# A change to a kernel

A Trainium2 kernel in raw Bass. Each change is traced through the code before it is run; then its result is given, and at the end why.

## The inputs

From the reference program:

~~~python
D_MODEL = 2048
BATCH = 1
SEQ = 512
DEPTH = 1
DEC_BATCH = 8
DEC_SEQ = 8
PAST_LEN = 2048
PAGE_SIZE = 128
D_MIX = D_MODEL
W_A = D_MIX // 2
W_B = D_MIX - W_A
HD_A = 128
H_A = W_A // HD_A
CHUNK = 128
H_B = 8
DV_B = W_B // H_B
DH_B = DV_B // 2
D_IN = 2 * W_A + 3 * W_B
D_FF = (11 * D_MODEL) // 4
CONV_W = 3
Q_BLOCK = 128
EPS = 1e-6
SPARE_NUM = 5
SPARE_DEN = 4
kernel_name = 'hymba_gmlp_diffattn_convffn_step'
_drawn_inputs = setup_inputs
def setup_inputs(seed: int = 0) -> dict:
    key = jax.random.key(seed)
    ks = jax.random.split(key, 26)
    n_pages = PAST_LEN // PAGE_SIZE
    n_phys = (DEC_BATCH * n_pages * SPARE_NUM) // SPARE_DEN
    f32 = jnp.float32
    nrm = lambda k, shape, s: jax.random.normal(k, shape, f32) * s
    gain = lambda k, n: 1.0 + 0.05 * jax.random.normal(k, (DEPTH, n), f32)
    perm = jax.random.permutation(ks[5], n_phys)[:DEC_BATCH * n_pages]
    return {
        'x_prompt': nrm(ks[0], (BATCH, SEQ, D_MODEL), 1.0),
        'x_sample': nrm(ks[1], (DEC_BATCH, DEC_SEQ, D_MODEL), 1.0),
        'cache_k': nrm(ks[2], (DEPTH, n_phys, PAGE_SIZE, H_B, DV_B), 1.0),
        'cache_v': nrm(ks[3], (DEPTH, n_phys, PAGE_SIZE, H_B, DV_B), 1.0),
        'state_conv': nrm(ks[4], (DEPTH, DEC_BATCH, CONV_W - 1, 2 * D_FF), 1.0),
        'page_table': perm.reshape(DEC_BATCH, n_pages).astype(jnp.int32),
        'g_pre_mix': gain(ks[6], D_MODEL),
        'w_in': nrm(ks[7], (DEPTH, D_MODEL, D_IN), D_MODEL ** -0.5),
        'g_v_a': 1.0 + 0.05 * jax.random.normal(ks[8], (DEPTH, H_A, HD_A), f32),
        'w_s': nrm(ks[9], (DEPTH, H_A, CHUNK, CHUNK), CHUNK ** -0.5),
        'b_s': 1.0 + 0.1 * jax.random.normal(ks[10], (DEPTH, H_A, CHUNK), f32),
        'lam_q1': nrm(ks[11], (DEPTH, DH_B), 0.1),
        'lam_k1': nrm(ks[12], (DEPTH, DH_B), 0.1),
        'lam_q2': nrm(ks[13], (DEPTH, DH_B), 0.1),
        'lam_k2': nrm(ks[14], (DEPTH, DH_B), 0.1),
        'g_subln': gain(ks[15], DV_B),
        'w_out': nrm(ks[16], (DEPTH, D_MIX, D_MODEL), D_MIX ** -0.5),
        'g_post_mix': gain(ks[17], D_MODEL),
        'g_pre_ffn': gain(ks[18], D_MODEL),
        'w_up': nrm(ks[19], (DEPTH, D_MODEL, 2 * D_FF), D_MODEL ** -0.5),
        'w_conv': nrm(ks[20], (DEPTH, CONV_W, 2 * D_FF), CONV_W ** -0.5),
        'b_conv': nrm(ks[21], (DEPTH, 2 * D_FF), 0.02),
        'w_down': nrm(ks[22], (DEPTH, D_FF, D_MODEL), D_FF ** -0.5),
        'g_post_ffn': gain(ks[23], D_MODEL),
    }
def setup_inputs(seed=0):
    import zlib
    import numpy as np
    out = dict(_drawn_inputs(seed))
    spreads = {}
    factors = {'b_conv': 3.502}
    for name, (base, spread) in spreads.items():
        noise = np.random.default_rng([zlib.crc32(name.encode()), seed]).standard_normal(out[name].shape)
        drawn = base * np.exp(spread * noise) if base else spread * noise
        out[name] = __import__('jax').numpy.asarray(drawn.astype(out[name].dtype))
    for name, factor in factors.items():
        out[name] = (out[name] * factor).astype(out[name].dtype)
    return out
~~~

## The kernel

This version passes the check below. Parts that the changes do not touch are left out, as marked.

~~~python
import numpy as np
import concourse.bass as bass
from concourse import mybir
P = 128
ALU = mybir.AluOpType
ACT = mybir.ActivationFunctionType
AX = mybir.AxisListType
F32 = mybir.dt.float32
F32R = mybir.dt.float32r
I32 = mybir.dt.int32
D = 2048
SEQ = 512
DB, DT = 8, 8
NS = DB * DT
T = SEQ + NS
TH = T // 2
KD = D // P
# ... lines 18 to 23 left out
KF = FF // P
GRP = 4
ROUNDS = KF // GRP
# ... lines 27 to 30 left out
UNIT = 1024
# ... lines 32 to 36 left out
OPS = 7
SLOTS = 3
A11, A12, A21, A22 = range(4)
O_A11, O_S1, O_S3, O_S2, O_A12, O_A22, O_S4 = range(OPS)
B12 = OPS
# ... lines 42 to 44 left out
FIRST_USE = ((0, A11), (0, A12), (0, A21), (0, A22), (1, A11), (1, A21), (1, A12), (1, A22))
U_END = U_FFN + 2 * KD
U_WIDE = U_OUT + 6
HM = KD // 2
MID0, LAST0 = 4, 7
MP = GRP // 2 * (LAST0 - MID0)
MW = MP * P
N_FIRST = HM * MID0
N_MID = OPS * HM
LAST_PARTS = ((0, 7), (7, 10), (10, 13), (13, 16))
IN_UNITS = 4 * (IN1 - IN0)
UNITS = U_FFN + 2 * 2 * KF + KF * KD // 8 + IN_UNITS
IN_N = IN1 - IN0
IN_OPS = OPS * IN_N
UP0 = 2
UP_RING = 4 + OPS * (KF - UP0)
UP_OPS = IN_OPS + 4 + UP_RING
PLAIN = (A11, A21, A12, A22)
# ... lines 63 to 86 left out
def seq(n, o):
    return 4 + OPS * (n - UP0) + ops_of(n).index(o)
# ... lines 89 to 92 left out
FIRST_ORDER = [(mm, r) for mm in range(HM) for r in range(MID0)]
LAST_ORDER = ([(0, mm, r) for r in range(LAST0, ROUNDS) for mm in range(2)]
              + [(0, mm, r) for mm in range(2, HM) for r in range(LAST0, ROUNDS)]
              + [(1, mm, r) for mm in range(HM) for r in range(LAST0, ROUNDS)])
DN_RAW = (A21, A11, A22, A12)
MID_AT = UP_OPS + N_FIRST
LAST_AT = MID_AT + N_MID
def mid_order(m):
    return EDGE_ORDER if m == HM - 1 else OP_ORDER
def mid_at(m, o):
    return MID_AT + OPS * m + mid_order(m).index(o)
def last_slot(k):
    return (k + KD - 7) % KD
def in_order(n):
    return EDGE_ORDER if n == IN0 else OP_ORDER
def in_seq(n, o):
    return OPS * (n - IN0) + in_order(n).index(o)
def ring(at_):
    return (at_ - IN_OPS - 4) % SLOTS
def first_last(mm):
    return UP_OPS + GRP * mm + GRP - 1
def last_last(half, mm):
    return LAST_AT + max(p for p, (a, b, _) in enumerate(LAST_ORDER) if (a, b) == (half, mm))
def down_unit(r, mm):
    return U_FFN + 4 + 24 * r + 16 + mm - (4 if r == ROUNDS - 1 else 0)
# ... lines 118 to 126 left out
def build(nc, xT, wstream, kpages, vpages, state, ptab, consts, lams, wsT, wblk, bs,
# ... lines 128 to 136 left out
    def sb(name, shape, dt=F32, at=None):
# ... lines 138 to 146 left out
        return nc.alloc_sbuf_tensor_at(name, shape, dt, offset=off)
    xh_at = top[0]
    xh = sb("xh", [P, KD, T], F32R)
    xl = sb("xl", [P, KD, T], F32R)
    wraw = sb("wraw", [P, RAW, UNIT])
    wh = sb("wh", [P, HL, UNIT], F32R)
    wl = sb("wl", [P, HL, UNIT], F32R)
# ... lines 154 to 166 left out
    t_hi = nc.alloc_sbuf_tensor_at("t_hi", [P, 4, HK, TH], F32R, offset=free0)
    t_sums = nc.alloc_sbuf_tensor_at("t_sums", [P, 4, HK, TH], F32, offset=a[0])
# ... lines 169 to 180 left out
    sq0 = nc.alloc_sbuf_tensor_at("sq0", [P, 2, 2, T], F32, offset=a[0] - 4 * T * 4)
    acc0 = nc.alloc_sbuf_tensor_at("acc0", [P, 2, T], F32, offset=a[0] + 2 * T * 4)
# ... lines 183 to 224 left out
    xo = nc.alloc_sbuf_tensor_at("xo", [P, 2, 2, KD, TH], F32R, offset=xh_at)
    places = [xh_at + q * 2 * HK * TH * 4 for q in range(4)] + [free0 + q * 2 * HK * TH * 4 for q in range(3)]
    ro = [places[q] for q in (0, 2, 3, 4, 1, 5, 6, 5)]
    reg = [nc.alloc_sbuf_tensor_at(f"reg{o}", [P, 2, HK, TH], F32R, offset=ro[o]) for o in range(OPS + 1)]
    raw_of = {o: nc.alloc_sbuf_tensor_at(f"opraw{o}", [P, HK, TH], F32, offset=ro[o] + HK * TH * 4)
              for o in (O_S1, O_S3, O_S2, O_A22)}
    w_at = xh_at + 2 * KD * T * 4
    def unit_at(name, q, dt):
        return nc.alloc_sbuf_tensor_at(name, [P, UNIT], dt, offset=w_at + q * UNIT * 4)
# ... lines 234 to 239 stand in the diff
    ia = [unit_at(f"ia{q}", (0, 6, 1, 2)[q], F32) for q in range(4)]
    ih = [unit_at(f"ih{q}", 3 + q, F32R) for q in range(SLOTS)]
    il = [unit_at(f"il{q}", 7 + q, F32R) for q in range(SLOTS)]
    assert RAW + 2 * HL == 10 and OPS % SLOTS == 1
# ... lines 244 to 251 left out
    wmore = sb("wmore", [P, 2, UNIT], at=d)
    assert d[1] <= mix_at and max(ro) + 2 * HK * TH * 4 <= mix_at
    early = nc.alloc_sbuf_tensor_at("early", [P, H - 1, T], F32, offset=free0)
    assert (H - 1) * T <= PSLOTS // 2 * H * P
    mix = nc.alloc_sbuf_tensor_at("mix", [P, KD, T], F32, offset=mix_at)
    f = [mix_at, 0]
    p1 = [nc.alloc_sbuf_tensor_at(f"p1_{i}", [P, TH], F32, offset=R_at + i * TH * 4) for i in range(2)]
# ... lines 259 to 267 left out
    y = nc.alloc_sbuf_tensor_at("y", [P, KD, T], F32, offset=free0)
    g = [free0 + KD * T * 4, 0]
    gq = nc.alloc_sbuf_tensor_at("gq", [P, 8, MP, TH], F32R, offset=g[0])
# ... lines 271 to 314 left out
    u_hi, u_lo, u_sum, u_used = (sem(x) for x in ("unit_hi", "unit_lo", "unit_sum", "unit_used"))
# ... lines 316 to 323 left out
    gd_landed = m_landed
    g_hi, g_lo = sem("g_hi"), sem("g_lo")
# ... lines 326 to 328 left out
    v, sc, pl, te, sy = nc.vector, nc.scalar, nc.gpsimd, nc.tensor, nc.sync
# ... lines 330 to 338 left out
    def w_split_hi(base, c, per=0, j=0):
# ... lines 340 to 342 left out
        sc.activation(wh[:, c % HL, :], wraw[:, c % RAW, :], ACT.Copy).then_inc(w_hi, 1)
# ... lines 344 to 347 left out
    def unit_mm(bank, base, c, hi, lo, k0, nk, first, last, col=0, per=0, j=0, k_sem=None):
# ... lines 349 to 362 left out
    def tile_mm(bank, base, c, per=0, j=0, k_sem=None):
        unit_mm(bank, base, c, xh, xl, 0, 8, True, False, per=per, j=j, k_sem=k_sem).then_inc(w_used, 1)
        unit_mm(bank, base, c + 1, xh, xl, 8, 8, False, True, per=per, j=j, k_sem=k_sem).then_inc(w_used, 1)
# ... lines 366 to 393 left out
    def view(half_k, half_t, k0, k1):
        return mix[:, HK * half_k + k0:HK * half_k + k1, TH * half_t:TH * (half_t + 1)]
    MID_SRC = {O_A11: A11, O_S1: A21, O_S3: A11, O_S2: A11, O_A12: A12, O_A22: A22, O_S4: A12}
# ... lines 397 to 399 left out
    def staged_at(o):
        j = 3 * STAGED.index(o)
        return [t[:, j:j + 3, :].rearrange("p k n -> p (k n)") for t in (xl, xh)]
    def mid_form(o, i):
# ... lines 404 to 407 left out
        return xl[:, k, cols], xh[:, k, cols]
# ... lines 409 to 437 left out
    def _(sp):
# ... lines 439 to 443 left out
        for q, (k0, k1) in enumerate(X_PARTS):
            sp.dma_start(xraw[:, k0:k1, :], xT[:, k0:k1, :]).then_inc(x_landed[q], 16)
# ... lines 446 to 471 left out
        in_load(IN0, A11)
        sp.wait_ge(w_lo, 8)
        in_load(IN0, A21)
        sp.wait_ge(w_used, 5)
        in_load(IN0, A22)
        in_load(IN0, A12)
        qk_store(0)
        for n in range(IN0, IN1):
            if n + 1 < IN1:
                sp.wait_ge(u_lo, in_seq(n, O_S1) + 1)
                in_load(n + 1, A21)
# ... lines 483 to 489 left out
            if n + 1 < IN1:
                sp.wait_ge(u_sum, 4 * (n - IN0) + 4)
                in_load(n + 1, A11)
                sp.wait_ge(u_lo, in_seq(n, O_A22) + 1)
                in_load(n + 1, A22)
                sp.wait_ge(u_lo, in_seq(n, O_S4) + 1)
                in_load(n + 1, A12)
# ... lines 497 to 500 left out
        sp.wait_ge(u_sum, 4 * (IN1 - IN0))
# ... lines 502 to 553 left out
        def raw_part(t, k0, k1, n0, n1):
            return xo[:, t, 1, k0:k1, n0:n1].bitcast(F32)
# ... lines 556 to 581 left out
        def up_load(p, role):
            u = row_of(up_unit(p, role))
            raw = ua if p else za
            sp.dma_start(raw[role][:], wstream[u * P:(u + 1) * P, :]).then_inc(u_landed[role], 16)
        sp.wait_ge(w_lo, U_END - 3)
        up_load(0, A11)
        sp.wait_ge(w_lo, U_END - 2)
        up_load(0, A12)
        sp.wait_ge(w_used, U_END - 3)
        up_load(0, A21)
        sp.wait_ge(w_used, U_END - 1)
        up_load(0, A22)
        sp.wait_ge(w_used, U_END)
        sp.wait_ge(u_hi, IN_OPS + 3)
        up_load(1, A11)
        up_load(1, A21)
# ... lines 598 to 600 left out
        up_load(1, A12)
        up_load(1, A22)
# ... lines 603 to 605 left out
        for role in PLAIN:
# ... lines 607 to 611 left out
        for n in range(UP0, KF):
            if n + 1 < KF:
                sp.wait_ge(u_lo, at(n, O_S1) + 1)
                up_load(n + 1, A21)
            g_store(n - 1 if n > UP0 else 0)
            if n + 1 < KF:
                sp.wait_ge(u_sum, 4 * IN_N + 4 * (n - UP0 + 1))
                up_load(n + 1, A11)
                sp.wait_ge(u_lo, at(n, O_A22) + 1)
                up_load(n + 1, A22)
                sp.wait_ge(u_lo, at(n, O_S4) + 1)
                up_load(n + 1, A12)
            if n == UP0:
                g_store(1)
        def g_load(r):
            sp.dma_start(xh[:, GRP * r:GRP * r + GRP, :].bitcast(F32), g_d[GRP * r:GRP * r + GRP].rearrange("k p n -> p k n")
                         ).then_inc(gd_landed[r], 16)
        def last_g_load(i):
            k0, k1 = LAST_PARTS[i]
            sp.dma_start(xh[:, last_slot(k0):last_slot(k0) + k1 - k0, :].bitcast(F32),
                         g_d[GRP * LAST0 + k0:GRP * LAST0 + k1].rearrange("k p n -> p k n")).then_inc(gd_landed[i], 16)
        def unit_load(q, r, mm):
            u = row_of(down_unit(r, mm))
            sp.dma_start(ua[DN_RAW[q % 4]][:], wstream[u * P:(u + 1) * P, :]).then_inc(u_landed[DN_RAW[q % 4]], 16)
        def first_unit_load(q):
            if q >= 4:
                sp.wait_ge(u_lo, UP_OPS + q - 3)
            elif DN_RAW[q] == A11:
                sp.wait_ge(u_sum, 4 * IN_N + 4 * (KF - UP0))
            else:
                sp.wait_ge(u_lo, at(KF - 1, {A21: O_S1, A22: O_A22, A12: O_S4}[DN_RAW[q]]) + 1)
            mm, r = FIRST_ORDER[q]
            unit_load(q, r, mm)
# ... lines 645 to 651 stand in the diff
                sp.wait_ge(u_lo, LAST_AT + p_ - 3)
            elif DN_RAW[p_] == A11:
                sp.wait_ge(u_sum, 4 * IN_N + 4 * (KF - UP0) + 4 * HM)
            else:
                sp.wait_ge(u_lo, mid_at(HM - 1, {A21: O_S1, A22: O_A22, A12: O_S4}[DN_RAW[p_]]) + 1)
            _, mm, r = LAST_ORDER[p_]
            unit_load(p_, r, mm)
# ... lines 659 to 667 left out
            for i, ap in enumerate(staged_at(o)):
                sp.dma_start(ap.bitcast(F32), form_d[STAGED.index(o), i]).then_inc(form_landed[STAGED.index(o)], 16)
        sp.wait_ge(g_stored[1], 16 * 8)
        sp.wait_ge(g_stored[0], 16 * 8)
        first_unit_load(0)
# ... lines 673 to 688 stand in the diff
        for c_ in range(2):
            for half in range(2):
                quarter_load(2 * c_ + half, c_, half)
        for q in range(7, N_FIRST):
            first_unit_load(q)
            if q == 14:
# ... lines 695 to 701 stand in the diff
            sp.wait_ge(u_lo, MID_AT - 3 + q)
            mid_load(0, role)
        sp.wait_ge(form_stored, 16 + 96)
        for q, o in enumerate(STAGED):
            sp.wait_ge(u_used, MID_AT - 3 + q)
            form_load(o)
# ... lines 708 to 717 stand in the diff
            mid_load(m + 1, A12)
        last_unit_load(0)
        sp.wait_ge(u_used, mid_at(HM - 1, O_A12) + 1)
        last_g_load(1)
        for p_ in range(1, 4):
            last_unit_load(p_)
        sp.wait_ge(u_used, mid_at(HM - 1, O_A22) + 1)
        last_g_load(2)
        sp.wait_ge(u_used, LAST_AT)
# ... lines 727 to 731 left out
        for p_ in range(4, len(LAST_ORDER)):
# ... lines 733 to 743 left out
    def _(act):
        def first_split_hi(u):
            act.wait_ge(w_landed[u % RAW], 16 * (u // RAW + 1))
            sc.activation(wh[:, u, :], wraw[:, u % RAW, :], ACT.Copy).then_inc(w_hi, 1)
        first_split_hi(0)
        act.wait_ge(c_landed, 16)
        def x_squares(k0, k1):
            for k in range(k0, k1):
# ... lines 752 to 755 left out
        def x_scale(k0, k1):
            for k in range(k0, k1):
                act.wait_ge(x_lo, k + 1)
                sc.activation(xraw[:, k, :], xraw[:, k, :], ACT.Copy, scale=cs[:, C_PRE + k:C_PRE + k + 1]
                              ).then_inc(x_scaled, 1)
        for q, (k0, k1) in enumerate(X_PARTS):
            act.wait_ge(x_landed[q], 16)
            for k in range(k0, k1):
                sc.activation(xh[:, k, :], xraw[:, k, :], ACT.Copy, scale=cs[:, C_PRE + k:C_PRE + k + 1]
# ... lines 765 to 781 left out
        def in_hi(n, o):
            q = in_seq(n, o)
            i = n - IN0
            if o == O_A11:
                act.wait_ge(u_landed[A11], 16 * i + 16)
            elif o == O_A12:
                act.wait_ge(u_landed[A12], 16 * i + 16)
            elif o == O_A22:
                act.wait_ge(u_landed[A22], 16 * i + 16)
            else:
                act.wait_ge(u_sum, 4 * i + {O_S3: 1, O_S1: 2, O_S2: 3, O_S4: 4}[o])
            if q < SLOTS:
                act.wait_ge(w_used, U_QK + 6 + q)
            else:
                act.wait_ge(u_used, q - SLOTS + 1)
            src = {O_A11: A11, O_S1: A21, O_S3: A11, O_S2: A11, O_A12: A12, O_A22: A22, O_S4: A12}[o]
            sc.activation(ih[q % SLOTS][:], ia[src][:], ACT.Copy).then_inc(u_hi, 1)
        def t_split_hi(o):
            act.wait_ge(t_sum, 4 if o in (O_S1, O_S3) else 8)
            for c_ in range(2):
                k0, k1 = 4 * c_, 4 * c_ + 4
                sc.activation(t_hi[:, T_FORM[o], k0:k1, :], t_sums[:, T_FORM[o], k0:k1, :], ACT.Copy
                              ).then_inc(t_hid, 1)
        def in_p1(n):
            act.wait_ge(u_used, in_seq(n, O_A11) + 1)
            wait_past(act, u2_done, n - IN0)
            sc.activation(ip1[:], prod(n, O_A11), ACT.Copy).then_inc(p1_done, 1)
        def sample_cols(h):
# ... lines 810 to 813 left out
            for z in range(2):
                o = 2 * DT * t + DT * z
                sc.activation(qst[t][DH * z:DH * z + DH, :, o:o + DT],
                              zt[t][0][DH * z:DH * z + DH, SEQ:T].rearrange("p (b n) -> p b n", b=DB),
                              ACT.Copy).then_inc(smp, 1)
            act.wait_ge(k_evac, h + 1)
            sc.activation(kns[:, :, h, :], zt[t][1][:, SEQ:T].rearrange("p (b n) -> p b n", b=DB), ACT.Copy
# ... lines 821 to 847 left out
        for u in range(U_V, U_V + 4):
# ... lines 849 to 851 left out
            else:
                act.wait_ge(u_used, IN_OPS - SLOTS + u - U_V)
            sc.activation(wh[:, u % HL, :], wraw[:, u % RAW, :], ACT.Copy).then_inc(w_hi, 1)
        for c in range(4):
            w_split_hi(U_V, c)
        def batch(j, first=False, last=False):
            wait_past(act, s["spv_ready"], j)
            def copy_scores(g_):
                act.wait_ge(pg_used, 2 * PAGES * j + 4 * g_ + 4)
                sc.activation(S[:, SEQ * g_:SEQ * (g_ + 1)], pb[:, 2 + g_ % 2, :], ACT.Copy
# ... lines 862 to 901 left out
            sc.activation(vaT[:], vg[:], ACT.Copy, scale=cs[:, bass.ds(C_VA + j, 1)]).then_inc(s["va_gained"], 1)
# ... lines 903 to 936 left out
        def mix_hi(t, k):
# ... lines 938 to 943 left out
            if k == KD - 1:
                act.wait_ge(s["b_done"], H)
                n = TH if t == 0 else SEQ - TH
                ins = sc.activation(xo[:, t, 0, k, 0:n], po[:, TH * t:TH * t + n], ACT.Copy)
                if t:
                    act.wait_ge(s["bs_done"], DB)
                    ins = sc.activation(xo[:, t, 0, k, n:TH], bsmp[:, H - 1, :], ACT.Copy)
            else:
                ins = sc.activation(xo[:, t, 0, k, :], mix_raw(t, k), ACT.Copy)
            ins.then_inc(m_hi, 1)
        def out_hi(u):
            act.wait_ge(*out_landed(u))
            act.wait_ge(w_used, u - 3)
            sc.activation(wh[:, u % HL, :], out_raw(u), ACT.Copy).then_inc(w_hi, 1)
# ... lines 958 to 963 left out
        def out_copy(t, m):
            act.wait_ge(c_landed, 16)
            sc.activation(mix_half(t, m), out_bank(t, m), ACT.Copy, scale=cs[:, C_POST + m:C_POST + m + 1]
# ... lines 967 to 980 left out
        def fill_hi(o):
            i = FORMS.index(o)
            for c_ in range(2):
                k0, k1 = 4 * c_, 4 * c_ + 4
                if o in (O_A11, O_A12, B12, O_S4):
                    act.wait_ge(f_scaled, HK * i + k1)
                    src = view(*{O_A11: (0, 0), O_A12: (1, 0), B12: (0, 1), O_S4: (1, 1)}[o], k0, k1)
                else:
                    act.wait_ge(f_raw, 2 * (i - 4) + c_ + 1)
                    src = raw_of[o][:, k0:k1, :]
                sc.activation(reg[o][:, 0, k0:k1, :], src, ACT.Copy).then_inc(f_hi, 1)
        def first_hi(q, role):
            act.wait_ge(u_landed[role], 16 * IN_N + 16)
            act.wait_ge(w_used, U_END + (-3, -2, -2, -1)[role])
            sc.activation(zh[role][:], za[role][:], ACT.Copy).then_inc(u_hi, 1)
# ... lines 996 to 1031 left out
        first_hi(3, A22)
# ... lines 1033 to 1037 left out
        def unit_hi(n, o):
            q = seq(n, o)
            if o == O_A11:
                act.wait_ge(u_landed[A11], 16 * IN_N + 16 * n + 16)
            elif o == O_A12:
                act.wait_ge(u_landed[A12], 16 * IN_N + 16 * n + 16)
            elif o == O_A22:
                act.wait_ge(u_landed[A22], 16 * IN_N + 16 * n + 16)
            else:
                act.wait_ge(u_sum, 4 * IN_N + 4 * (n - UP0) + {O_S3: 1, O_S1: 2, O_S2: 3, O_S4: 4}[o])
            act.wait_ge(u_used, IN_OPS + 4 + q - SLOTS + 1)
            src = {O_A11: A11, O_S1: A21, O_S3: A11, O_S2: A11, O_A12: A12, O_A22: A22, O_S4: A12}[o]
            sc.activation(uh[q % SLOTS][:], ua[src][:], ACT.Copy).then_inc(u_hi, 1)
        def plain_hi(role):
# ... lines 1052 to 1054 left out
            sc.activation(uh[q % SLOTS][:], ua[role][:], ACT.Copy).then_inc(u_hi, 1)
        def c11(n):
            if n:
                act.wait_ge(u_used, (at(n, O_A12) if n >= UP0 else plain_at(A12)) + 1)
# ... lines 1059 to 1065 left out
            sc.activation(ubs[n % 2][0][:, 2:2 + TH], prod(n, O_A12), ACT.Copy).then_inc(c11_done, 1)
# ... lines 1067 to 1081 left out
        def p1_copy(n):
# ... lines 1083 to 1086 left out
            sc.activation(p1[n % 2][:], prod(n, O_A11), ACT.Copy).then_inc(p1_done, 1)
# ... lines 1088 to 1090 left out
        plain_hi(A11)
        plain_hi(A21)
        fill_hi(O_S1)
        plain_hi(A12)
        fill_hi(O_S3)
        plain_hi(A22)
        fill_hi(O_S2)
        fill_hi(O_A22)
        o_ = ops_of(UP0)
# ... lines 1100 to 1132 left out
        def ring_hi(at_, raw):
            act.wait_ge(u_used, at_ - SLOTS + 1)
            n_ = raw.shape[-1]
            sc.activation(uh[ring(at_)][:, 0:n_], raw, ACT.Copy).then_inc(u_hi, 1)
        def first_hi_(q):
            role = DN_RAW[q % 4]
            act.wait_ge(u_landed[role], 16 * (IN_N + KF + q // 4 + 1))
            ring_hi(UP_OPS + q, ua[role][:])
        def mid_hi(m, o):
            if o in (O_A11, O_A12, O_A22):
# ... lines 1143 to 1149 stand in the diff
            ring_hi(LAST_AT + p_, ua[role][:])
# ... lines 1151 to 1177 stand in the diff
                quarter_hi(2, 4)
                quarter_hi(3, 5)
            if q == 16:
                act.wait_ge(g_sum, 8 + 4)
                quarter_hi(2, 5)
            if q == 18:
                quarter_hi(0, 6)
                quarter_hi(4, 7)
            if q == 25:
                act.wait_ge(form_stored, 16 + 96)
                quarter_hi(1, 5)
                quarter_hi(3, 2)
# ... lines 1190 to 1197 stand in the diff
        last_hi(2)
        last_g_hi(2)
        last_g_hi(3)
        last_hi(3)
        def y_square(half, k):
            act.wait_ge(dn_done, KD + KD * half + k + 1)
            wait_past(act, y_acc, X_ADDS + (KD - 1) * half + k - 1)
            if k < 2:
                act.wait_ge(u_used, LAST_AT)
            cols = slice(TH * half, TH * (half + 1))
            sc.activation(sql[:, k % 2, cols], y[:, k, cols], ACT.Square).then_inc(y_sq, 1)
# ... lines 1209 to 1215 stand in the diff
                if half and mm == 0:
                    root(0, 0, 6)
                for k in range(2 * mm, 2 * mm + 2):
                    y_square(half, k)
        root(1, 2, 7)
    @block.gpsimd
    def _(pool):
# ... lines 1223 to 1297 left out
        def ring_lo(at_, q):
            pool.wait_ge(u_hi, at_ + 1)
            pl.tensor_tensor(ul[ring(at_)][:], ua[DN_RAW[q % 4]][:], uh[ring(at_)][:].bitcast(F32),
                             ALU.subtract).then_inc(u_lo, 1)
        pool.wait_ge(u_lo, UP_OPS)
        for q in range(N_FIRST):
# ... lines 1304 to 1307 left out
        pool.wait_ge(u_lo, LAST_AT)
        for p_ in range(len(LAST_ORDER)):
            ring_lo(LAST_AT + p_, p_)
    @block.vector
    def _(dve):
# ... lines 1313 to 1315 left out
        def add_x_squares(k0, k1):
            for k in range(k0, k1):
# ... lines 1318 to 1320 left out
        for q, (k0, k1) in enumerate(X_PARTS):
            dve.wait_ge(x_landed[q], 16)
            for k in range(k0, k1):
                dve.wait_ge(x_hi, k + 1)
                v.scalar_tensor_tensor(out=xl[:, k, :], in0=xraw[:, k, :], scalar=cs[:, C_PRE + k:C_PRE + k + 1],
                                       in1=xh[:, k, :].bitcast(F32), op0=ALU.mult, op1=ALU.subtract
# ... lines 1327 to 1376 left out
        def in_lo(n, o):
            q = in_seq(n, o)
            dve.wait_ge(u_hi, q + 1)
            src = {O_A11: A11, O_S1: A21, O_S3: A11, O_S2: A11, O_A12: A12, O_A22: A22, O_S4: A12}[o]
            v.tensor_tensor(il[q % SLOTS][:], ia[src][:], ih[q % SLOTS][:].bitcast(F32),
                            ALU.subtract).then_inc(u_lo, 1)
        def in_s3(n):
            dve.wait_ge(u_landed[A21], 16 * (n - IN0) + 16)
            dve.wait_ge(u_lo, in_seq(n, O_A11) + 1)
            v.tensor_tensor(ia[A11][:], ia[A11][:], ia[A21][:], ALU.subtract).then_inc(u_sum, 1)
        def in_s1(n):
            dve.wait_ge(u_landed[A22], 16 * (n - IN0) + 16)
            dve.wait_ge(u_sum, 4 * (n - IN0) + 1)
            v.tensor_tensor(ia[A21][:], ia[A21][:], ia[A22][:], ALU.add).then_inc(u_sum, 1)
        def in_s2(n):
            dve.wait_ge(u_lo, in_seq(n, O_S3) + 1)
            v.tensor_tensor(ia[A11][:], ia[A22][:], ia[A11][:], ALU.subtract).then_inc(u_sum, 1)
        def in_s4(n):
            dve.wait_ge(u_sum, 4 * (n - IN0) + 3)
            dve.wait_ge(u_lo, in_seq(n, O_A12) + 1)
            v.tensor_tensor(ia[A12][:], ia[A12][:], ia[A11][:], ALU.subtract).then_inc(u_sum, 1)
# ... lines 1398 to 1676 left out
        def fill_sum(o, c_):
            k0, k1 = 4 * c_, 4 * c_ + 4
# ... lines 1679 to 1683 left out
            elif o == O_S3:
                ins = v.tensor_tensor(out, view(1, 1, k0, k1), view(0, 1, k0, k1), ALU.subtract)
            elif o == O_S2:
                dve.wait_ge(f_raw, 3 + c_)
                ins = v.tensor_tensor(out, raw_of[O_S3][:, k0:k1, :], view(0, 0, k0, k1), ALU.add)
            else:
                dve.wait_ge(f_raw, 5 + c_)
                dve.wait_ge(u_used, plain_at(A21) + 1)
                ins = v.tensor_tensor(out, view(1, 0, k0, k1), raw_of[O_S2][:, k0:k1, :], ALU.subtract)
            ins.then_inc(f_raw, 1)
        def fill_lo(o, c_):
            i = FORMS.index(o)
            k0, k1 = 4 * c_, 4 * c_ + 4
# ... lines 1697 to 1701 left out
            if o in (O_A11, O_A12, B12, O_S4):
                src = view(*{O_A11: (0, 0), O_A12: (1, 0), B12: (0, 1), O_S4: (1, 1)}[o], k0, k1)
            else:
                src = raw_of[o][:, k0:k1, :]
            v.tensor_tensor(reg[o][:, 1, k0:k1, :], src, reg[o][:, 0, k0:k1, :].bitcast(F32),
                            ALU.subtract).then_inc(f_lo, 1)
        def first_lo(q, role):
            dve.wait_ge(u_hi, IN_OPS + q + 1)
# ... lines 1710 to 1744 left out
        for k in range(0, KD, 2):
            h_two(1, k)
            if k == 2:
                first_lo(3, A22)
# ... lines 1749 to 1757 left out
        def unit_lo(n, o):
            q = seq(n, o)
            dve.wait_ge(u_hi, at(n, o) + 1)
            src = {O_A11: A11, O_S1: A21, O_S3: A11, O_S2: A11, O_A12: A12, O_A22: A22, O_S4: A12}[o]
            v.tensor_tensor(ul[q % SLOTS][:], ua[src][:], uh[q % SLOTS][:].bitcast(F32),
                            ALU.subtract).then_inc(u_lo, 1)
        def sum_s3(n):
            dve.wait_ge(u_landed[A21], 16 * IN_N + 16 * n + 16)
            dve.wait_ge(u_lo, at(n, O_A11) + 1)
            v.tensor_tensor(ua[A11][:], ua[A11][:], ua[A21][:], ALU.subtract).then_inc(u_sum, 1)
        def sum_s1(n):
            dve.wait_ge(u_landed[A22], 16 * IN_N + 16 * n + 16)
            dve.wait_ge(u_sum, 4 * IN_N + 4 * (n - UP0) + 1)
            v.tensor_tensor(ua[A21][:], ua[A21][:], ua[A22][:], ALU.add).then_inc(u_sum, 1)
        def sum_s2(n):
            dve.wait_ge(u_lo, at(n, O_S3) + 1)
            v.tensor_tensor(ua[A11][:], ua[A22][:], ua[A11][:], ALU.subtract).then_inc(u_sum, 1)
        def sum_s4(n):
            dve.wait_ge(u_sum, 4 * IN_N + 4 * (n - UP0) + 3)
            dve.wait_ge(u_lo, at(n, O_A12) + 1)
            v.tensor_tensor(ua[A12][:], ua[A12][:], ua[A11][:], ALU.subtract).then_inc(u_sum, 1)
# ... lines 1779 to 1788 left out
        def second_half(n, t, base_, prod_):
            to = ubs[n % 2][t]
            v.tensor_tensor(to[:, 2 + TH:2 + SEQ], base_[:, 0:SEQ - TH], prod_[:, 0:SEQ - TH], ALU.add)
            return v.tensor_tensor(smp_new(to), by_seq(base_[:, SEQ - TH:TH]), by_seq(prod_[:, SEQ - TH:TH]),
# ... lines 1793 to 1819 left out
        def plain_lo(role):
            q = PLAIN.index(role)
            dve.wait_ge(u_hi, plain_at(role) + 1)
            v.tensor_tensor(ul[q % SLOTS][:], ua[role][:], uh[q % SLOTS][:].bitcast(F32), ALU.subtract).then_inc(u_lo, 1)
        def plain_out(t):
            dve.wait_ge(u_used, plain_at(A22) + 1)
# ... lines 1826 to 1842 left out
        plain_lo(A11)
        plain_lo(A21)
        forms(fill_sum, O_S1, O_S3, O_S2)
        forms(fill_lo, O_S1)
        plain_lo(A12)
        forms(fill_lo, O_S3)
        plain_lo(A22)
# ... lines 1850 to 1856 left out
        o_ = ops_of(UP0)
# ... lines 1858 to 1899 left out
            unit_lo(n, o_[5])
            sums_u(n)
            sum_c22(n)
            unit_lo(n, o_[6])
# ... lines 1904 to 1915 stand in the diff
                            ).then_inc(g_lo, 1)
        def quarter_sum(to, a_, b_, op):
            v.tensor_tensor(flat(gq_raw[:, to]), flat(gq_raw[:, a_]), flat(gq_raw[:, b_]), op).then_inc(g_sum, 1)
        for k in range(KD):
# ... lines 1920 to 1936 left out
                dve.wait_ge(u_used, first_last(m // 2) + 1)
            else:
                dve.wait_ge(dn_ready, m // 2 + 1)
            v.tensor_copy(halves(y[:, m, :]), tile_out(2 * (m % 4))).then_inc(dn_done, 1)
# ... lines 1941 to 1967 stand in the diff
            dve.wait_ge(u_used, mid_at(m, O_A11) + 1)
            if m == 0:
                dve.wait_ge(dn_done, KD)
            v.tensor_tensor(y_at(m, 0, 0), y_at(m, 0, 0), prod(m, O_A11), ALU.add).then_inc(p1_done, 1)
        def y_p5(m):
            dve.wait_ge(u_used, mid_at(m, O_S1) + 1)
            v.tensor_tensor(y_at(m, 1, 1), y_at(m, 1, 1), prod(m, O_S1), ALU.add).then_inc(c22_done, 1)
        def y_p7(m):
            dve.wait_ge(u_used, mid_at(m, O_S3) + 1)
            dve.wait_ge(c22_done, IN_N + KF + m + 1)
            v.tensor_tensor(y_at(m, 1, 1), y_at(m, 1, 1), prod(m, O_S3), ALU.add).then_inc(u3_done, 1)
        def y_u(m):
            dve.wait_ge(u_used, mid_at(m, O_S2) + 1)
# ... lines 1981 to 1984 left out
        def y_p2(m):
            dve.wait_ge(u_used, mid_at(m, O_A12) + 1)
            dve.wait_ge(p1_done, IN_N + KF - UP0 + m + 1)
            v.tensor_tensor(y_at(m, 0, 0), y_at(m, 0, 0), prod(m, O_S2), ALU.add).then_inc(c11_done, 1)
        def y_p4(m):
            dve.wait_ge(u_used, mid_at(m, O_A22) + 1)
            dve.wait_ge(u2_done, IN_N + KF - UP0 + m + 1)
            v.tensor_tensor(y_at(m, 1, 0), y_at(m, 1, 0), prod(m, O_A22), ALU.add).then_inc(c21_done, 1)
        def y_p3(m):
            dve.wait_ge(u_used, mid_at(m, O_S4) + 1)
            dve.wait_ge(u2_done, IN_N + KF - UP0 + m + 1)
            v.tensor_tensor(y_at(m, 0, 1), y_at(m, 0, 1), prod(m, O_S4), ALU.add).then_inc(c12_done, 1)
        def last_sum(half, m):
            if m % 2:
                dve.wait_ge(u_used, last_last(half, m // 2) + 1)
# ... lines 2000 to 2013 left out
                v.scalar_tensor_tensor(out=y[:, q, cols], in0=y[:, q, cols], scalar=cs[:, C_LAST + q:C_LAST + q + 1],
                                       in1=hres[:, q, cols], op0=ALU.mult, op1=ALU.add).then_inc(y_done, 1)
        for m in range(KD):
            first_sum(m)
# ... lines 2018 to 2024 stand in the diff
                dve.wait_ge(g_sum, 8 + 2)
# ... lines 2026 to 2049 stand in the diff
            if m < HM - 1:
                mid_s2(m)
            y_p1(m)
            mid_lo(m, o_[3])
            if m == HM - 1:
                mid_s2(m)
            y_p5(m)
            mid_lo(m, o_[4])
            mid_s4(m)
            y_p7(m)
# ... lines 2060 to 2071 stand in the diff
            for m in range(KD):
                if m:
                    add_squares(half, m - 1)
                last_sum(half, m)
                if half and m == 2:
# ... lines 2077 to 2083 left out
    def _(pe):
# ... lines 2085 to 2094 left out
        unit_mm(4, U_QK, 4, xh, xl, 0, 8, True, False).then_inc(w_used, 1)
        sum_squares(6, (x_acc, X_ADDS, acc0[:, 0, :]), (x_acc, X_ADDS, acc0[:, 1, :]))
        unit_mm(4, U_QK, 5, xh, xl, 8, 8, False, True).then_inc(w_used, 1)
        pe.wait_ge(sq_root, 1)
        tile_mm(6, U_QK, 6)
        def in_op(n, o):
# ... lines 2101 to 2130 left out
            out, h_, l_ = prod(n, o), ih[q % SLOTS], il[q % SLOTS]
            opens, again = o in (O_A11, O_S1, O_S3, O_S2), o in (O_A12, O_A22, O_S4)
            for k in range(HK):
# ... lines 2134 to 2139 left out
                else:
                    kk, half = {O_A11: (k, 0), O_A12: (HK + k, 0), O_S4: (HK + k, 1)}[o]
                    xhk, xlk = xh[:, kk, TH * half:TH * (half + 1)], xl[:, kk, TH * half:TH * (half + 1)]
# ... lines 2143 to 2163 left out
        unit_mm(4, U_V, 0, xh, xl, 0, 8, True, False).then_inc(w_used, 1)
        unit_mm(4, U_V, 1, xh, xl, 8, 8, False, True).then_inc(w_used, 1)
# ... lines 2166 to 2170 left out
        def batch(j):
            def half_unit(n):
                m = unit_mm(0, U_HEADS, n // 2, xh, xl, 4 * n % KD, 4, n % 4 == 0, n % 4 == 3,
# ... lines 2174 to 2389 left out
        for role in (A11, A21, A12, A22):
# ... lines 2391 to 2438 left out
        for role in PLAIN:
# ... lines 2440 to 2443 left out
        def first_unit(q, mm, r):
            at_ = UP_OPS + q
            pe.wait_ge(u_lo, at_ + 1)
            for a in range(2):
# ... lines 2448 to 2450 left out
                for kk in range(GRP):
                    k = GRP * r + kk
                    if mm == 0 and a == 0:
                        pe.wait_ge(g_lo, k + 1)
# ... lines 2455 to 2464 left out
        def mid_op(m_, o):
            at_ = mid_at(m_, o)
            pe.wait_ge(u_lo, at_ + 1)
            two_back = IN_N + KF + m_ - 1
            if o == O_A11:
# ... lines 2470 to 2473 left out
                if m_ == 0:
                    pe.wait_ge(g_lo, KD + OPS)
# ... lines 2476 to 2492 left out
            b_ = bank(m_, {O_S2: O_A11, O_A12: O_S2}.get(o, o))
# ... lines 2494 to 2502 left out
        def last_unit(p_, half, mm, r):
            at_ = LAST_AT + p_
            pe.wait_ge(u_lo, at_ + 1)
            for a in range(2):
# ... lines 2507 to 2515 left out
                for kk in range(GRP):
                    k = GRP * (r - LAST0) + kk
                    if half == 0 and mm == 0 and a == 0:
                        pe.wait_ge(g_lo, KD + OPS + k + 1)
# ... lines 2520 to 2529 left out
        for q, (mm, r) in enumerate(FIRST_ORDER):
# ... lines 2531 to 2538 left out
        for p_, (half, mm, r) in enumerate(LAST_ORDER):
# ... lines 2540 to 2614 left out
~~~

## The check

Each version is built for the chip and then run in the instruction-level simulator with its race detector on. The run must end, and the outputs must be finite and agree with the reference within bounds. A version can fail by a data race, a semaphore race, a deadlock, NaN or inf, wrong values, a read of memory that it has not written, or a refusal by the build. The simulator fills memory that was never written with NaN and refuses most reads of bytes that still belong to an earlier tile.

## Change 1, to the kernel above

~~~diff
--- before.py
+++ after.py
@@ -234,6 +234,13 @@
     ua = [unit_at(f"ua{q}", (5, 7, 9, 6)[q], F32) for q in range(4)]
     uh = [unit_at(f"uh{q}", (0, 1, 4)[q], F32R) for q in range(SLOTS)]
     ul = [unit_at(f"ul{q}", (2, 3, 8)[q], F32R) for q in range(SLOTS)]
+    spare = nc.alloc_sbuf_tensor_at("spare", [P, 3, UNIT], F32, offset=w_at + 5 * UNIT * 4)
+    def thirds(ap):
+        return ap[:, 0:MW].rearrange("p (a n) -> p a n", n=2 * P)
+    def mid_raw(m, role):
+        if role == A11 and m in (2, 4, 6):
+            return spare[:, :, MW:UNIT]
+        return thirds(ua[role])
     za = [unit_at(f"za{q}", (0, 1, 6, 4)[q], F32) for q in range(4)]
     zh = [unit_at(f"zh{q}", (2, 3, 7, 8)[q], F32R) for q in range(4)]
     zl = [unit_at(f"zl{q}", (0, 1, 6, 4)[q], F32R) for q in range(4)]
@@ -645,7 +652,7 @@
         def mid_load(m, role):
             u = row_of(down_unit(MID0, m))
             rows = wstream[u * P:(u + 24 * (LAST0 - MID0)) * P, 2 * P * role:2 * P * (role + 1)]
-            sp.dma_start(ua[role][:, 0:MW].rearrange("p (a n) -> p a n", n=2 * P),
+            sp.dma_start(mid_raw(m, role),
                          rows.rearrange("(a b p) n -> b p a n", b=24, p=P)[0]).then_inc(u_landed[role], 16)
         def last_unit_load(p_):
             if p_ >= 4:
@@ -673,16 +680,16 @@
         sp.wait_ge(u_used, at(KF - 1, O_A11) + 1)
         for r in range(2):
             g_load(r)
+        first_unit_load(1)
         sp.wait_ge(u_used, at(KF - 1, O_A12) + 1)
         for r in range(2, 4):
             g_load(r)
-        for q in range(1, 4):
+            first_unit_load(r)
+        for q in range(4, 7):
             first_unit_load(q)
         g_store(KF - 1)
         sp.wait_ge(hist_cp, 2 * KF)
         sp.dma_start(hist_out, hs[:]).then_inc(hist_stored, 16)
-        for q in range(4, 7):
-            first_unit_load(q)
         sp.wait_ge(g_stored[0], 16 * KF // 2)
         sp.wait_ge(g_stored[1], 16 * KF // 2)
         sp.wait_ge(hist_stored, 16)
@@ -695,7 +702,7 @@
                 sp.wait_ge(g_lo, KD + 2)
                 form_store(O_A12, 4, 6)
                 form_store(O_S4, 5, 7)
-            if q == 20:
+            if q == 23:
                 sp.wait_ge(g_lo, KD + 3)
                 form_store(O_A22, 5, 2)
         for q, role in enumerate(DN_RAW):
@@ -708,10 +715,14 @@
         sp.wait_ge(u_used, MID_AT)
         last_g_load(0)
         for m in range(HM - 1):
+            if m:
+                sp.wait_ge(u_sum, 4 * IN_N + 4 * (KF - UP0) + 4 * m)
+                mid_load(m + 1, A11)
             sp.wait_ge(u_lo, mid_at(m, O_S1) + 1)
             mid_load(m + 1, A21)
-            sp.wait_ge(u_sum, 4 * IN_N + 4 * (KF - UP0) + 4 * m + 4)
-            mid_load(m + 1, A11)
+            if not m:
+                sp.wait_ge(u_sum, 4 * IN_N + 4 * (KF - UP0) + 4)
+                mid_load(1, A11)
             sp.wait_ge(u_lo, mid_at(m, O_A22) + 1)
             mid_load(m + 1, A22)
             sp.wait_ge(u_lo, mid_at(m, O_S4) + 1)
@@ -1143,7 +1154,9 @@
                 act.wait_ge(u_landed[{O_A11: A11, O_A12: A12, O_A22: A22}[o]], 16 * (IN_N + KF + HM + m + 1))
             else:
                 act.wait_ge(u_sum, 4 * IN_N + 4 * (KF - UP0) + 4 * m + {O_S3: 1, O_S1: 2, O_S2: 3, O_S4: 4}[o])
-            ring_hi(mid_at(m, o), ua[MID_SRC[o]][:, 0:MW])
+            at_ = mid_at(m, o)
+            act.wait_ge(u_used, at_ - SLOTS + 1)
+            sc.activation(thirds(uh[ring(at_)]), mid_raw(m, MID_SRC[o]), ACT.Copy).then_inc(u_hi, 1)
         def last_hi(p_):
             role = DN_RAW[p_ % 4]
             act.wait_ge(u_landed[role], 16 * (IN_N + KF + 2 * HM + p_ // 4 + 1))
@@ -1151,27 +1164,29 @@
         def g_split_hi(k):
             act.wait_ge(gd_landed[k // GRP], (16, 48, 0, 0)[k // GRP] + 16)
             sc.activation(xl[:, k, :], xh[:, k, :].bitcast(F32), ACT.Copy).then_inc(g_hi, 1)
+        def last_k_hi(k):
+            sc.activation(xl[:, last_slot(k), :], xh[:, last_slot(k), :].bitcast(F32), ACT.Copy).then_inc(g_hi, 1)
         def last_g_hi(i):
-            k0, k1 = LAST_PARTS[i]
             act.wait_ge(gd_landed[i], (16, 48, 0, 0)[i] + 32)
-            for k in range(k0, k1):
-                sc.activation(xl[:, last_slot(k), :], xh[:, last_slot(k), :].bitcast(F32), ACT.Copy).then_inc(g_hi, 1)
+            for k in range(*LAST_PARTS[i]):
+                last_k_hi(k)
         def quarter_hi(raw, to):
             sc.activation(flat(gq[:, to]), flat(gq_raw[:, raw]), ACT.Copy).then_inc(g_hi, 1)
+        first_hi_(0)
         act.wait_ge(u_used, at(KF - 1, O_S1) + 1)
         for k in range(KD):
             if k == HK:
                 act.wait_ge(u_used, at(KF - 1, O_S3) + 1)
             g_split_hi(k)
-            if k in (5, 7):
-                first_hi_((k - 5) // 2)
+            if k in (7, 11):
+                first_hi_((k - 3) // 4)
             if k == 5:
                 c11(KF - 1)
         conv_tap2(KF - 1, 1)
         conv_tap2(KF - 1, 0)
-        first_hi_(2)
+        first_hi_(3)
         gelu(KF - 1)
-        for q in range(3, N_FIRST):
+        for q in range(4, N_FIRST):
             first_hi_(q)
             if q == 8:
                 act.wait_ge(quarter_landed, 32 + 128)
@@ -1190,8 +1205,10 @@
         for m in range(HM):
             for i, o in enumerate(mid_order(m)):
                 mid_hi(m, o)
-                if m == 2 and i == 3:
-                    last_g_hi(0)
+                if m and i == 3:
+                    if m == 1:
+                        act.wait_ge(gd_landed[0], 48)
+                    last_k_hi(m - 1)
         last_hi(0)
         last_g_hi(1)
         last_hi(1)
@@ -1209,7 +1226,8 @@
         done = 4
         for half in range(2):
             for mm in range(HM):
-                upto = min(last_last(half, mm) - LAST_AT + 5, len(LAST_ORDER))
+                ahead = 5 if half or mm > 1 else 3
+                upto = min(last_last(half, mm) - LAST_AT + ahead, len(LAST_ORDER))
                 for p_ in range(done, upto):
                     last_hi(p_)
                 done = upto
@@ -1904,12 +1922,14 @@
         def g_split_lo(k):
             dve.wait_ge(g_hi, k + 1)
             v.tensor_tensor(xh[:, k, :], xh[:, k, :].bitcast(F32), xl[:, k, :].bitcast(F32), ALU.subtract).then_inc(g_lo, 1)
+        def last_k_lo(k):
+            z = last_slot(k)
+            dve.wait_ge(g_hi, KD + OPS + k + 1)
+            v.tensor_tensor(xh[:, z, :], xh[:, z, :].bitcast(F32), xl[:, z, :].bitcast(F32), ALU.subtract
+                            ).then_inc(g_lo, 1)
         def last_g_lo(i):
             for k in range(*LAST_PARTS[i]):
-                z = last_slot(k)
-                dve.wait_ge(g_hi, KD + OPS + k + 1)
-                v.tensor_tensor(xh[:, z, :], xh[:, z, :].bitcast(F32), xl[:, z, :].bitcast(F32), ALU.subtract
-                                ).then_inc(g_lo, 1)
+                last_k_lo(k)
         def quarter_lo(n_, raw, hi_, to):
             dve.wait_ge(g_hi, KD + n_ + 1)
             v.tensor_tensor(flat(gq[:, to]), flat(gq_raw[:, raw]), flat(gq[:, hi_]).bitcast(F32), ALU.subtract
@@ -1941,27 +1961,27 @@
         def mid_lo(m, o):
             z = ring(mid_at(m, o))
             dve.wait_ge(u_hi, mid_at(m, o) + 1)
-            v.tensor_tensor(ul[z][:, 0:MW], ua[MID_SRC[o]][:, 0:MW], uh[z][:, 0:MW].bitcast(F32), ALU.subtract
+            v.tensor_tensor(thirds(ul[z]), mid_raw(m, MID_SRC[o]), thirds(uh[z]).bitcast(F32), ALU.subtract
                             ).then_inc(u_lo, 1)
-        def raw_sum(to, a_, b_, op):
-            v.tensor_tensor(ua[to][:, 0:MW], ua[a_][:, 0:MW], ua[b_][:, 0:MW], op).then_inc(u_sum, 1)
+        def raw_sum(m, to, a_, b_, op):
+            v.tensor_tensor(mid_raw(m, to), mid_raw(m, a_), mid_raw(m, b_), op).then_inc(u_sum, 1)
         def sums_of(m):
             return 4 * IN_N + 4 * (KF - UP0) + 4 * m
         def mid_s3(m):
             dve.wait_ge(u_landed[A21], 16 * (IN_N + KF + HM + m + 1))
             dve.wait_ge(u_lo, mid_at(m, O_A11) + 1)
-            raw_sum(A11, A11, A21, ALU.subtract)
+            raw_sum(m, A11, A11, A21, ALU.subtract)
         def mid_s1(m):
             dve.wait_ge(u_landed[A22], 16 * (IN_N + KF + HM + m + 1))
             dve.wait_ge(u_sum, sums_of(m) + 1)
-            raw_sum(A21, A21, A22, ALU.add)
+            raw_sum(m, A21, A21, A22, ALU.add)
         def mid_s2(m):
             dve.wait_ge(u_lo, mid_at(m, O_S3) + 1)
-            raw_sum(A11, A22, A11, ALU.subtract)
+            raw_sum(m, A11, A22, A11, ALU.subtract)
         def mid_s4(m):
             dve.wait_ge(u_sum, sums_of(m) + 3)
             dve.wait_ge(u_lo, mid_at(m, O_A12) + 1)
-            raw_sum(A12, A12, A11, ALU.subtract)
+            raw_sum(m, A12, A12, A11, ALU.subtract)
         def y_at(m, row, half):
             return y[:, 2 * m + row, TH * half:TH * (half + 1)]
         def y_p1(m):
@@ -2018,7 +2038,6 @@
             if m == 3:
                 quarter_lo(0, 2, 4, 6)
                 quarter_lo(1, 3, 5, 7)
-            if m == 6:
                 dve.wait_ge(form_stored, 16 + 64)
                 quarter_sum(4, 1, 0, ALU.subtract)
                 quarter_sum(1, 3, 1, ALU.subtract)
@@ -2026,24 +2045,30 @@
                 quarter_sum(3, 1, 0, ALU.add)
                 dve.wait_ge(g_sum, 8 + 3)
                 quarter_sum(2, 2, 3, ALU.subtract)
+            if m == 6:
+                quarter_lo(2, 2, 5, 2)
             if m == 8:
-                quarter_lo(2, 2, 5, 2)
-            if m == 10:
                 quarter_lo(3, 0, 6, 0)
                 quarter_lo(4, 4, 7, 4)
-            if m == 13:
+            if m == 11:
                 quarter_lo(5, 1, 5, 1)
                 quarter_lo(6, 3, 2, 3)
-        dve.wait_ge(u_lo, MID_AT)
+            if m == 13:
+                dve.wait_ge(u_lo, MID_AT)
+                mid_lo(0, mid_order(0)[0])
+                mid_s3(0)
+                mid_s1(0)
+            if m == 14:
+                mid_lo(0, mid_order(0)[1])
         for m in range(HM):
             o_ = mid_order(m)
-            mid_lo(m, o_[0])
-            mid_s3(m)
-            mid_s1(m)
             if m:
+                mid_lo(m, o_[0])
+                mid_s3(m)
+                mid_s1(m)
                 y_p2(m - 1)
                 y_p4(m - 1)
-            mid_lo(m, o_[1])
+                mid_lo(m, o_[1])
             if m:
                 y_p3(m - 1)
             mid_lo(m, o_[2])
@@ -2060,12 +2085,12 @@
             mid_lo(m, o_[5])
             y_u(m)
             mid_lo(m, o_[6])
-            if m == 3:
-                last_g_lo(0)
+            if m:
+                last_k_lo(m - 1)
         y_p2(HM - 1)
-        last_g_lo(1)
         y_p4(HM - 1)
         y_p3(HM - 1)
+        last_g_lo(1)
         last_g_lo(2)
         last_g_lo(3)
         for half in range(2):
~~~

### Trace

1. The hunks, in order.
- Layout: adds `spare` (units 5 to 7 of the `w_at` area), `thirds` and `mid_raw`.
- `mid_load`: its destination becomes `mid_raw(m, role)`.
- SP start of the down projection: `first_unit_load(1..6)` moves ahead of `g_store(KF - 1)` and the history store.
- SP: the `form_store(O_A22, 5, 2)` point moves from q 20 to q 23.
- SP mid loop: for m > 0 the A11 load moves to the front of the trip, waiting on `u_sum` at 4m instead of 4m+4.
- ACT: `mid_hi` uses `mid_raw`; `last_k_hi` is split out and spread over m = 1..7; `first_hi_` moves earlier; `ahead` becomes 3 for the first two tiles.
- DVE: `last_k_lo` is split out; quarter sums and lows move earlier; the first mid lows and sums move into the `first_sum` loop.

2. Are the `spare` shapes and bytes right? MP = 2·3 = 6 and MW = 768. `spare[:, :, MW:UNIT]` is [128, 3, 256], and `thirds` gives [128, 3, 256]. The DMA source is three blocks of 256 columns. The bytes are columns 768 to 1023 of units 5, 6 and 7, which are `ua[A11]`, `ua[A22]` and `ua[A12]`. Mid loads write only columns 0 to 767, so live data does not collide. The raw operands are fp32 in SBUF, and all shapes are equal. The DMA writes `spare` before it is read. This closes.

3. Do first or last units still use those tails? `mid_load(0, role)` waits for `u_lo` at MID_AT-3+q, and the first spare load (m = 2) also follows `u_sum` of trip 0, so first-unit reads are over. Afterwards `last_unit_load(1)` writes all of unit 5 only once `u_sum` reaches 4·HM, after every DVE read for m = 6. Units 6 and 7 are rewritten later on SP. This closes.

4. Is data overwritten by the earlier A11 load? `mid_load(m + 1, A11)` now waits for the sums of m-1.
- Trip m = 2 loads m = 3 into `ua[A11]`, last used by m = 1. `u_sum` +8 covers `mid_s4(1)`, which the old loop also used to free that buffer.
- Trip 3 loads m = 4 into `spare`, last used by m = 2; +12 covers it.
- Trip 6 loads m = 7 into `ua[A11]`, last used by m = 5; +24 covers it.

The bytes are safe.

5. Are the completion counts safe too? Every A11 load does `.then_inc(u_landed[role], 16)` on the one semaphore `u_landed[A11]`, whichever buffer it fills. ACT waits for load m with `16 * (IN_N + KF + HM + m + 1)`. With B = 16·(IN_N + KF + HM), load 1 needs B+32 and load 2 needs B+48.

By hand, SP trip 0 waits for `u_sum` +4, issues load 1 of A11, waits for `u_lo` of A22(0), issues A22, waits for `u_lo` of S4(0), and issues A12. Trip 1 waits for `u_sum` at +4·1, already met in trip 0, and issues load 2 of A11.

Does anything between prove that load 1 landed? A22(0) and S4(0) are operations of m = 0, whose lows DVE makes from m = 0 data. `mid_lo(1, ...)`, the first DVE work depending on load 1, comes after them. So nothing does: load 1 and load 2 may be in flight together on one semaphore.

6. Might a queue order close it? The Trainium skill's DMA page says completion is not FIFO per issuing engine, and that when two DMAs in flight share one semaphore, the later one's increments can fill the earlier one's count. So ACT's wait for B+32 on load 1 can be met by increments of load 2, and `mid_hi(1, O_A11)` may then read `ua[A11]` before load 1 has landed.

The removed wait is what ordered this: `u_sum` 4m+4 covered `mid_s3(m)`, which follows the low of A11(m) and therefore ACT's landing wait.

7. Does it recur? In trip 2, the wait is +8, ending with `mid_s4(1)`, and SP previously waited for `u_lo` of S4(1). Load 2 is consumed first by `mid_hi(2, O_A11)`, which neither implies. So loads 2 and 3 are unordered as well. Trip 6 has +24 before load 7, while load 6 is proved only by sum 25 or later. The fault repeats on every trip from 1 to 6. Loads of A21, A22 and A12 keep waits on lows of the same m, so they remain sound.

8. Does the SP/ACT reordering hang? `first_unit_load(6)` waits for `u_lo` UP_OPS+3, needing highs 0, 1 and 2. ACT issues 0 before the k loop and 1 and 2 at k = 7 and 11, whose ring waits reach at most `u_used` UP_OPS. `first_hi_(3)` needs `u_used` UP_OPS+1, meaning PE unit 0 and `g_lo` 4, before `gelu(KF - 1)`. Whether DVE's last gated product stands before its g lows lies in lines left out. No cycle shows in printed lines.

9. Does the early DVE work hang? At m = 13, `u_lo` MID_AT needs high 31, which needs `u_used` MID_AT-3, meaning 29 first units done, through the first unit of tile 7; its banks follow `first_sum` 10 and 11, already past. `mid_lo(0, first)` needs `u_used` MID_AT-2 and the next MID_AT-1, in the same tile. At m = 3 the wait for `form_stored` 80 is fed at q 14, needing `u_lo` UP_OPS+11 and `g_lo` KD+2, both available by then. No hang appears.

10. Are the spread g splits in order? `last_k_hi(m - 1)` for m = 1..7 covers k 0..6, exactly `LAST_PARTS[0]`, with the landing wait of 48 = 16+32 made at m = 1. `last_k_lo` waits for each matching high, in the same order. With `ahead` 3, `upto` is 9 at mm = 0, past the last needed unit, p = 6. This closes.

11. Weighing: buffers, shapes and progress hold where printed. The fault is the shared landing semaphore. Nothing orders A11 load m before load m + 1 in trips 1 to 6, and the first such pair, loads 1 and 2, is separated only by lows of m = 0. A detector that checks which increments can meet a wait should object at ACT's A11 waits. The same fault can cause a read of incompletely landed data, but the ambiguous wait itself comes first. The forecast is a semaphore race.

Verdict before the run: it fails with a semaphore race (chance of passing: 14 in 100).

### Result

The version failed with a semaphore race.

~~~text
SemaphoreRace: Activation (I-6423) waits for semaphore $215 unit_landed0 >= 1008, which can be met by SP (I-2758) (incremented it to 1008) and also by SP (I-2764) (incremented it to 1024): on hardware the wait may pass after either.
~~~

## Trying a fix

Steps 5 to 7 found this. `unit_landed0` is `u_landed[A11]`; the Activation wait for 1008 in `mid_hi` counts the load by SP I-2758, while the next A11 load, I-2764, raises it to 1024 without being ordered after that landing.

~~~diff
--- before.py
+++ after.py
@@ -718,4 +718,5 @@
             if m:
                 sp.wait_ge(u_sum, 4 * IN_N + 4 * (KF - UP0) + 4 * m)
+                sp.wait_ge(u_landed[A11], 16 * (IN_N + KF + HM + m + 1))
                 mid_load(m + 1, A11)
             sp.wait_ge(u_lo, mid_at(m, O_S1) + 1)
~~~

In trips 1 to 6 SP now waits for the full count of A11 load m before issuing load m + 1, so the later increments follow the counted ones. Load m was issued in the previous trip and its buffer was already free, so the new wait closes no cycle. Load 1 and the last units keep sufficient waits. The remaining risk is a second fault in the reordered quarter forms or in left-out lines. Chance of passing: 84 in 100.

The patched version passed the check.

The run confirms that waiting for A11 load m before issuing load m + 1 clears the race and lets the check end; it was not run on a chip. The patch cures the fault in trips 1 to 6. It gives up only having two A11 loads in flight; the second buffer and the early A11 position stay. The reordered quarter forms passed along with the rest but were not tested alone.

## Why change 1 failed

The rule that decides the case comes from the Trainium skill's DMA page: two DMAs in flight on one semaphore can fill each other's count, so where a wait counts only the earlier load, the later one is safe only if it is issued after something that proves that the earlier load landed. The passing kernel had that through `4 * m + 4`, which includes `mid_s3(m)` and so ACT's landing wait. On a chip (not run), ACT could read stale weights.

The trace in hindsight. Step 5 decided it: lows of m = 0 prove nothing about load 1. Step 6 named what the removed wait had covered.

Two phrases are false. Step 1 says that `first_unit_load(1..6)` moves ahead of `g_store(KF - 1)` and the history store; loads 1 to 3 already stood ahead of both, and only 4 to 6 pass them. Step 7 says load 6 "is proved only by sum 25 or later". The high of A11(6) already proves it, and so does its low; sum 25 is merely the first `u_sum` value that does. The conclusion for trips 1 to 6 stands.

The recounts hold: MW 768, `u_used` MID_AT-3, `form_stored` 80, `upto` 9. Step 8 left its `gelu` doubt on left-out lines. The patched version, which keeps that order, passed.

To carry over. When a change gives alternate loads a second buffer and loosens the wait before the load, check the shared landing semaphore as well as the bytes: while both loads count on one semaphore and the consumer's wait counts only up to load m, some wait must prove that load m landed before load m+1 is issued. A separate semaphore for each buffer lifts that need between loads into different buffers.
